# A change to a kernel

A Trainium2 kernel in Tile. Each change is traced through the code before it is run; then its result is given, and at the end why.

## The inputs

From the reference program:

~~~python
D_MODEL = 2048
BATCH = 1
SEQ = 256
DEPTH = 1
DEC_BATCH = 8
DEC_SEQ = 4
PAST_LEN = 2048
PAGE_SIZE = 128
N_META = 16
D_FF = 256 * ((8 * D_MODEL // 3 + 255) // 256)
W_POOL = D_MODEL // 2
W_SSM = D_MODEL // 2
POOL_WINDOWS = (2, 4, 8, 16)
N_POOL_GROUPS = len(POOL_WINDOWS)
POOL_GW = W_POOL // N_POOL_GROUPS
POOL_HIST = max(POOL_WINDOWS) - 1
SSM_GS = 16
N_SSM_GROUPS = W_SSM // SSM_GS
SSM_STATE = 64
W_IN = W_POOL + W_SSM + 2 * D_MODEL
RMS_EPS = 1e-6
kernel_name = "gated_pool_s5_macaron_decoder_step"
~~~

The reference program's inputs, by name, type and shape:

~~~text
x_prompt: float32 [1, 256, 2048]
x_sample: float32 [8, 4, 2048]
state_pool: float32 [1, 8, 15, 1024]
state_ssm_re: float32 [1, 8, 64, 64]
state_ssm_im: float32 [1, 8, 64, 64]
meta_tokens: float32 [16, 2048]
norm_ffn1: float32 [1, 2048]
ffn1_w_gate: float32 [1, 2048, 5632]
ffn1_w_up: float32 [1, 2048, 5632]
ffn1_w_down: float32 [1, 5632, 2048]
norm_mix: float32 [1, 2048]
w_in: float32 [1, 2048, 6144]
b_gate: float32 [1, 4096]
pool_w: float32 [1, 4, 256, 256]
pool_scale: float32 [1, 1024]
ssm_lambda_re: float32 [1, 64, 64]
ssm_lambda_im: float32 [1, 64, 64]
ssm_log_dt: float32 [1, 64]
ssm_b_re: float32 [1, 64, 64, 16]
ssm_b_im: float32 [1, 64, 64, 16]
ssm_c_re: float32 [1, 64, 16, 64]
ssm_c_im: float32 [1, 64, 16, 64]
ssm_d: float32 [1, 1024]
glu_w: float32 [1, 1024, 1024]
glu_b: float32 [1, 1024]
w_branch_a: float32 [1, 1024, 2048]
w_branch_b: float32 [1, 1024, 2048]
w_out: float32 [1, 2048, 2048]
norm_ffn2: float32 [1, 2048]
ffn2_w_gate: float32 [1, 2048, 5632]
ffn2_w_up: float32 [1, 2048, 5632]
ffn2_w_down: float32 [1, 5632, 2048]
final_norm: float32 [2048]
~~~

## The kernel

This version passes the check below. Parts that the changes do not touch are left out, as marked.

~~~python
import math
from contextlib import ExitStack
import concourse.bass as bass
import concourse.tile as tile
from concourse import mybir
from concourse.masks import make_identity
from concourse._compat import with_exitstack
F32 = mybir.dt.float32
F32R = mybir.dt.float32r
I32 = mybir.dt.int32
AF = mybir.ActivationFunctionType
ALU = mybir.AluOpType
PSUM = bass.MemoryType.PSUM
DRAM = bass.MemoryType.DRAM
P = 128
D = 2048
KD = D // P
DFF = 5632
NF = DFF // P
NMETA = 16
NPR = 256
NB = 8
NS = 4
NT = NMETA + NPR + NB * NS
NL = NT - NMETA
S0 = NMETA + NPR
EPS = 1e-6
FC = 4
KC = 4
AHEAD = 1
RAW = 4
SETRATE = 1.25
MIXRATE = 2.2
WP = 1024
KW = WP // P
HIST = 15
WINDOWS = (2, 4, 8, 16)
NJ = 32
JB = 2
NA = S0 // 16
NTV = 16 + NA
PAUSE = 2
FILL = 3
LAG = 6
BUFS = 6
KUFS = 6
MAGIC = 12582912.0
RSQRT_BITS = 1597463007.0 - 2147483648.0
TOK = [(0, 128), (128, 128), (256, 48)]
VROWS = {"norm_ffn1": (0, 16), "norm_mix": (16, 16), "norm_ffn2": (32, 16), "final_norm": (48, 16),
# ... lines 51 to 68 left out
def nm(g, s):
    g.uid += 1
    return f"{s}_{g.uid}"
def weight_order():
    def cols(name, c0, kd):
        return [(name, k0, KC, c0) for k0 in range(0, kd, KC)]
    def ffn_order(i):
        out = []
        down = lambda c: [(f"ffn{i}_w_down", c * FC, FC, q * 256) for q in range(8)]
        for p in range(NF // 2):
            out += cols(f"ffn{i}_w_gate", p * 256, KD) + cols(f"ffn{i}_w_up", p * 256, KD)
            if p >= 3 and p % 2 == 1:
                out += down((p - 3) // 2)
        return out + down(NF // FC - 1)
# ... lines 83 to 99 left out
class Weights:
    def __init__(self, g, pool):
        self.g, self.pool = g, pool
        self.order = weight_order()
        self.raw, self.parts = {}, {}
        self.loaded = self.nhi = self.nlo = self.used = 0
    def load(self):
        if self.loaded >= len(self.order):
            return
        g, i = self.g, self.loaded
        name, k0, kk, c0 = self.order[i]
        if name == "pool_w":
            src = g.I[name][0].rearrange("g (k p) c -> p (g k) c", p=P)[:, k0:k0 + kk]
        else:
            src = g.I[name][0][k0 * P:(k0 + kk) * P, c0:c0 + 256].rearrange("(k p) c -> p k c", p=P)
        self.raw[i] = self.pool.tile([P, KC, 256], F32, tag="raw", name=nm(g, "raw"), bufs=RAW)
        g.nc.sync.dma_start(self.raw[i], src)
        self.loaded += 1
    def high(self):
        i = self.nhi
        if i < len(self.order):
            hi = self.pool.tile([P, KC, 256], F32R, tag="whi", name=nm(self.g, "whi"), bufs=AHEAD + 2)
            self.g.nc.scalar.copy(hi, self.raw[i])
            self.parts[i] = hi
            self.nhi += 1
    def low(self):
        i = self.nlo
        if i < len(self.order):
            raw, hi = self.raw.pop(i), self.parts[i]
            lo = self.pool.tile([P, KC, 256], F32R, tag="wlo", name=nm(self.g, "wlo"), bufs=AHEAD + 2)
            self.g.nc.vector.tensor_tensor(lo, raw, hi.bitcast(F32), ALU.subtract)
            self.parts[i] = hi, lo
            self.nlo += 1
    def take(self, *key):
        i = self.used
        assert self.order[i] == key and self.nlo > i, (self.order[i], key)
        self.used += 1
        return self.parts.pop(i)
def setup(ctx, tc, I):
    g = Ctx()
    nc = tc.nc
    g.tc, g.nc, g.I = tc, nc, I
    g.uid = 0
    g.side, g.rate, g.owed, g.post, g.paused = None, 0, 0.0, [], False
    g.dram = ctx.enter_context(tc.tile_pool(name="dram", bufs=1, space=DRAM))
    g.const = ctx.enter_context(tc.tile_pool(name="const", bufs=1))
    g.w = Weights(g, ctx.enter_context(tc.tile_pool(name="wpool", bufs=2)))
    g.act = ctx.enter_context(tc.tile_pool(name="act", bufs=1))
    g.parts = {"X": (g.act, 2 * KD)}
    g.psum = ctx.enter_context(tc.tile_pool(name="psum", bufs=5, space=PSUM))
    g.psaux = ctx.enter_context(tc.tile_pool(name="psaux", bufs=3, space=PSUM))
    g.ident = g.const.tile([P, P], F32, name="ident")
    make_identity(nc, g.ident)
    g.ones = g.const.tile([P, P], F32, name="ones")
    nc.vector.memset(g.ones, 1.0)
    g.vec = g.const.tile([P, 120], F32, name="vec")
    g.hc = g.const.tile([P, NT + NTV + 2], F32, name="hc")
    g.isc = g.dram.tile([32, JB, NT], F32R, name="isc")
    return g
def load_vectors(g, pool):
    nc, I = g.nc, g.I
    vr = pool.tile([P, P], F32, name="vr")
    for name, (r0, n) in VROWS.items():
        src = I[name] if name == "final_norm" else I[name][0]
        nc.gpsimd.dma_start(vr[r0:r0 + n], src.rearrange("(k p) -> k p", p=P))
    nc.gpsimd.dma_start(g.hc, I["consts"])
    def turn(r0, n):
        ps = bank(g, "vt", aux=True)
        nc.tensor.transpose(ps[:, :n], vr[:n], g.ident[:n, :n])
        nc.vector.tensor_copy(g.vec[:, r0:n], ps[:, r0:n])
    return turn
def vcol(g, name, i):
    c = VROWS[name][0] + i
    return g.vec[:, c:c + 1]
def step(g):
# ... lines 175 to 179 left out
    while g.owed >= 1.0:
        g.owed -= 1.0
        got = next(g.side, None) if g.side is not None else None
        if got is None:
            g.side = None
        if got == PAUSE:
            g.rate, g.owed, g.paused = 0, 0.0, True
def flush(g):
    post, g.post = g.post, []
    for f in post:
        f()
def drain(g):
    while g.side is not None:
        if next(g.side, None) is None:
            g.side = None
def mm3(g, ps, wh, wl, x, start, stop):
    mm = g.nc.tensor.matmul
    mm(ps, wh, x[0], start=start, stop=False)
    mm(ps, wh, x[1], start=False, stop=False)
    mm(ps, wl, x[0], start=False, stop=stop)
def bank(g, name, aux=False):
    return (g.psaux if aux else g.psum).tile([P, 512], F32, tag="ps", name=nm(g, name))
def part(g, which, n):
    pool, bufs = g.parts[which]
    return pool.tile([P, NT], F32R, tag=which, name=nm(g, which), bufs=bufs)[:, :n]
def split(g, src, n, which, scale=None):
    nc = g.nc
    hi, lo = part(g, which, n), part(g, which, n)
    if scale is None:
        nc.scalar.copy(hi, src)
        nc.vector.tensor_tensor(lo, src, hi.bitcast(F32), ALU.subtract)
    else:
        nc.scalar.activation(hi, src, AF.Copy, scale=scale)
        nc.vector.scalar_tensor_tensor(lo, src, scale, hi.bitcast(F32), ALU.mult, ALU.subtract)
    return hi, lo
def splits(g, srcs, n, which):
    nc = g.nc
    out = [(part(g, which, n), part(g, which, n)) for _ in srcs]
    for (hi, lo), src in zip(out, srcs):
        nc.scalar.copy(hi, src)
    for (hi, lo), src in zip(out, srcs):
        nc.vector.tensor_tensor(lo, src, hi.bitcast(F32), ALU.subtract)
    return out
class Norm:
    def __init__(self, g, gain, n, which):
        self.g, self.gain, self.n, self.which = g, gain, n, which
        self.x = []
        self.acc = None
        self.sqs = []
        self.ss = self.r = None
        self.toks = [(0, P), (P, P), (n - P, P)]
    def add(self, xts, squares=True):
        g, n, nc = self.g, self.n, self.g.nc
        new = [(part(g, self.which, n), part(g, self.which, n)) for _ in xts]
        gain = [vcol(g, self.gain, len(self.x) + i) for i in range(len(xts))]
        for (hi, lo), xt, c in zip(new, xts, gain):
            nc.scalar.activation(hi, xt, AF.Copy, scale=c)
        if squares:
            self.summed()
            for xt in xts:
                self.square(xt)
        for (hi, lo), xt, c in zip(new, xts, gain):
            nc.vector.scalar_tensor_tensor(lo, xt, c, hi.bitcast(F32), ALU.mult, ALU.subtract)
        self.x.extend(new)
    def square(self, xt):
        g, n, nc = self.g, self.n, self.g.nc
        if self.acc is None:
            self.acc = g.act.tile([P, NT], F32, tag="acc", name=nm(g, "acc"))[:, :n]
            nc.scalar.activation(self.acc, xt, AF.Square)
        else:
            sq = g.act.tile([P, NT], F32, tag="sq", name=nm(g, "sq"), bufs=2)[:, :n]
            nc.scalar.activation(sq, xt, AF.Square)
            self.sqs.append(sq)
    def summed(self):
        for sq in self.sqs:
            self.g.nc.vector.tensor_tensor(self.acc, self.acc, sq, ALU.add)
        self.sqs.clear()
    def inverse(self):
        g, nc = self.g, self.g.nc
        y = g.act.tile([P, 3], F32, tag="rt", name=nm(g, "rt"))
        if self.ss is None:
            self.summed()
            ps = bank(g, "ss", aux=True)
            for i, (t0, tn) in enumerate(self.toks):
                nc.tensor.matmul(ps[:, 2 * i:2 * i + 2], self.acc[:, t0:t0 + tn], g.ones[:, :2], start=True, stop=True)
            rsqrt(g, y, ps[:, 0:6:2], [P, 3])
        else:
            nc.vector.tensor_reduce(y, self.ss, mybir.AxisListType.X, ALU.add)
            rsqrt(g, y, y, [P, 3])
        return y
    def begin(self):
        g = self.g
        y = self.inverse()
        self.dg = g.act.tile([P, 3, P], F32, tag="dg", name=nm(g, "dg"))
        g.nc.vector.tensor_tensor(self.dg, g.ident.unsqueeze(1).to_broadcast([P, 3, P]),
                                  y.unsqueeze(2).to_broadcast([P, 3, P]), ALU.mult)
    def spread(self):
        g = self.g
        pr = bank(g, "rb", aux=True)
        for i, (t0, tn) in enumerate(self.toks):
            g.nc.tensor.matmul(pr[:, t0:t0 + tn], g.ones, self.dg[:, i, :tn], start=True, stop=True)
        return pr[:, :self.n]
    def finish(self):
        self.r = self.g.act.tile([P, NT], F32, tag="rs_y", name=nm(self.g, "rs_y"), bufs=1)[:, :self.n]
        self.g.nc.vector.tensor_copy(self.r, self.spread())
    def scaled(self, xts, pool, pr):
        g, n, nc = self.g, self.n, self.g.nc
        held = None
        for m, xt in enumerate(list(xts) + [None]):
            if xt is not None:
                xn = pool.tile([P, NT], F32, tag="gs", name=nm(g, "xn"), bufs=2)[:, :n]
                nc.vector.scalar_tensor_tensor(xn, xt, vcol(g, self.gain, m), pr, ALU.mult, ALU.mult)
            if held is not None:
                nc.vector.tensor_tensor(held[1], held[2], held[0].bitcast(F32), ALU.subtract)
            if xt is not None:
                held = part(g, self.which, n), part(g, self.which, n), xn
                nc.scalar.copy(held[0], xn)
                self.x.append(held[:2])
                yield 1
def rsqrt(g, y, src, shape):
    V = g.nc.vector
    v, h, t = (g.act.tile(shape, F32, tag=f"rv{i}", name=nm(g, "rv")) for i in range(3))
    q = g.act.tile(shape, I32, tag="rq", name=nm(g, "rq"))
    V.tensor_scalar(v, src, 1.0 / D, EPS, ALU.mult, ALU.add)
    V.tensor_scalar(h, src, 0.5 / D, 0.5 * EPS, ALU.mult, ALU.add)
    V.tensor_scalar(q, v.bitcast(I32), -0.5, RSQRT_BITS, ALU.mult, ALU.add)
    cur = q.bitcast(F32)
    for _ in range(3):
        V.tensor_tensor(t, cur, cur, ALU.mult)
        V.tensor_tensor(t, t, h, ALU.mult)
        V.scalar_tensor_tensor(y, t, 1.5, cur, ALU.subtract, ALU.mult)
        cur = y
def load_x(g, tp, norm):
    nc, I = g.nc, g.I
    xp = I["x_prompt"][0]
    xs = I["x_sample"].rearrange("b s d -> (b s) d")
    Q = KC * P
    NQ = D // Q
    tks = []
    norm.ss = tp.tile([P, 3, NQ], F32, name="ss")
    nc.vector.memset(norm.ss, 1.0)
    rest = NT - 2 * P
    norm.toks = [(0, P), (P, P), (2 * P, rest)]
    def fetch(c):
        cs = slice(c * Q, (c + 1) * Q)
        tk = [tp.tile([P, Q], F32, tag=f"tok{i}", name=nm(g, "tok"), bufs=2) for i in range(3)]
        nc.sync.dma_start(tk[0][NMETA:], xp[0:P - NMETA, cs])
        nc.sync.dma_start(tk[0][:NMETA], I["meta_tokens"][:, cs])
        nc.sync.dma_start(tk[1], xp[P - NMETA:2 * P - NMETA, cs])
        nc.sync.dma_start(tk[2][:NMETA], xp[2 * P - NMETA:, cs])
        nc.sync.dma_start(tk[2][NMETA:rest], xs[:, cs])
        tks.append(tk)
    def turn(c):
        tk = tks[c]
        pss = []
        for f in range(KC):
            ps = bank(g, "tx", aux=f % 4 != 3)
            for t, (t0, tn) in zip(tk, norm.toks):
                nc.tensor.transpose(ps[:, t0:t0 + tn], t[:tn, f * P:(f + 1) * P], g.ident[:tn, :tn])
            pss.append(ps[:, :NT])
            norm.add([pss[f]], False)
            nc.vector.tensor_copy(g.x[c * KC + f], pss[f])
        for i, t in enumerate(tk):
            tn = P if i < 2 else rest
            sq = tp.tile([P, Q], F32, tag="sqt", name=nm(g, "sqt"), bufs=1)
            nc.scalar.activation(sq[:tn], t[:tn], AF.Square, accum_out=norm.ss[:tn, i, c:c + 1])
    return fetch, turn
def proj(g, name, c0, xs, n, kd, before=None):
    ps = [bank(g, "pj")[:, :n] for _ in range(2)]
    for k0 in range(0, kd, KC):
        if before is not None:
            before(k0 // KC)
        wh, wl = g.w.take(name, k0, KC, c0)
        for kk in range(KC):
            k = k0 + kk
            for f in range(2):
                fs = slice(f * P, (f + 1) * P)
                mm3(g, ps[f], wh[:, kk, fs], wl[:, kk, fs], xs[k], k == 0, k == kd - 1)
        step(g)
    return ps
def ffn(g, pool, norm, i, hpart, done, before=None):
    nc, n = g.nc, norm.n
    h = []
    nchunk = NF // FC
    def gate_up(p):
        gs = []
        pg = proj(g, f"ffn{i}_w_gate", p * 256, norm.x, n, KD, before if p == 0 else None)
        if p == 0:
            norm.begin()
        def gated():
            if norm.r is None:
                norm.finish()
            for ps in pg:
                t = pool.tile([P, NT], F32, tag="gs", name=nm(g, "gs"), bufs=2)[:, :n]
                nc.vector.tensor_tensor(t, ps, norm.r, ALU.mult)
                nc.scalar.activation(t, t, AF.Silu)
                gs.append(t)
        g.post.append(gated)
        pu = proj(g, f"ffn{i}_w_up", p * 256, norm.x, n, KD)
        def upped():
            us = [pool.tile([P, NT], F32, tag="us", name=nm(g, "us"), bufs=2)[:, :n] for _ in range(2)]
            for f in range(2):
                nc.vector.tensor_tensor(us[f], pu[f], norm.r, ALU.mult)
            for f in range(2):
                nc.vector.tensor_tensor(us[f], us[f], gs[f], ALU.mult)
            h.extend(splits(g, us, n, hpart))
        g.post.append(upped)
        if p == 0 and before is not None:
            g.started()
    def added(m, ps):
        xm = g.x[m][:, NT - n:]
        nc.vector.scalar_tensor_tensor(xm, ps, 0.5, xm, ALU.mult, ALU.add)
    def down(c):
        for q in range(8):
            wh, wl = g.w.take(f"ffn{i}_w_down", c * FC, FC, q * 256)
            pss = []
            for dd in range(2):
                ds_ = slice(dd * P, (dd + 1) * P)
                ps = bank(g, "dn")[:, :n]
                for kk in range(FC):
                    mm3(g, ps, wh[:, kk, ds_], wl[:, kk, ds_], h[c * FC + kk], kk == 0, kk == FC - 1)
                pss.append(ps)
            def out(m=q * 2, pss=pss):
                for dd in range(2):
                    added(m + dd, pss[dd])
                if c == nchunk - 1:
                    done(m)
            step(g)
            g.post.append(out)
    for p in range(NF // 2):
        gate_up(p)
        if p >= 3 and p % 2 == 1:
            down((p - 3) // 2)
    down(nchunk - 1)
def dexp(g, pool, dst, src):
    nc = g.nc
    shape = [P, NJ]
    a, n, q, rd = (pool.tile(shape, F32, tag=f"ex{i}", name=nm(g, "ex")) for i in range(4))
    ni = pool.tile(shape, I32, tag="exi", name=nm(g, "exi"))
# ... lines 419 to 430 left out
def ssm_setup(g):
    nc, I, tc = g.nc, g.I, g.tc
    V = nc.vector
    tt, ts_, stt = V.tensor_tensor, V.tensor_scalar, V.scalar_tensor_tensor
    C = g.const
    g.rdec = C.tile([P, NJ], F32, name="rdec")
    g.clhs = [C.tile([P, NJ, 32], F32, name=f"clhs{i}") for i in range(3)]
    g.esc = [g.dram.tile([P, 3, JB, NT], F32, name=f"esc{b}") for b in range(NJ // JB)]
    g.bsc = [g.dram.tile([P, 3 * JB, P], F32R, name=f"bsc{b}") for b in range(NJ // JB)]
    tv = g.hc[:, NT:NT + NTV]
    with ExitStack() as cs_:
        sp = cs_.enter_context(tc.tile_pool(name="ssmset", bufs=1))
        T = lambda name, shape, **k: sp.tile(shape, F32, name=nm(g, name), tag=name, **k)
        pr = T("pr", [96, P])
# ... lines 445 to 448 left out
        for _ in range(3):
            yield 1
        V.tensor_copy(pr[64:96].rearrange("j (a p) -> j a p", a=2), ld[64:96].unsqueeze(2).to_broadcast([32, 2, 64]))
        ps = bank(g, "pt", aux=True)
# ... lines 453 to 475 left out
        sp = c1.enter_context(tc.tile_pool(name="ssmtab", bufs=1))
        T = lambda name, shape, **k: sp.tile(shape, F32, name=nm(g, name), tag=name, **k)
        Tr, Ti = T("Tr", [P, NJ, NTV]), T("Ti", [P, NJ, NTV])
        HJ = NJ // 2
# ... lines 480 to 569 left out
        sp = cs_.enter_context(tc.tile_pool(name="ssmmat", bufs=1))
        T = lambda name, shape, **k: sp.tile(shape, F32, name=nm(g, name), tag=name, **k)
# ... lines 572 to 597 left out
        SB = [P, NJ, 16]
        bb = [T(f"bb{i}", SB) for i in range(2)]
        for i, name in enumerate(("ssm_b_re", "ssm_b_im")):
            nc.gpsimd.dma_start(bb[i], I[name][0].rearrange("(j a) p c -> (a p) j c", a=2))
        bc = lambda t: t.unsqueeze(2).to_broadcast(SB)
# ... lines 603 to 605 left out
        tt(m2, bb[1], bc(ci), ALU.mult)
        tt(bx[0], m1, m2, ALU.subtract)
        yield 1
        tt(m1, bb[0], bc(ci), ALU.mult)
# ... lines 610 to 614 left out
        cs = [T(f"cs{i}", [P, 8, 64]) for i in range(3)]
        for i, name in enumerate(("ssm_c_im", "ssm_c_re")):
            nc.gpsimd.dma_start(cs[2 - i], I[name][0].rearrange("(i g) c p -> (g c) i p", i=8))
        tt(cs[0], cs[1], cs[2], ALU.subtract)
        yield 1
        cx = [T(f"cx{i}", [P, 8, 2, 64]) for i in range(3)]
# ... lines 621 to 624 left out
        G = 4
        bds = {}
        def spread(h, i):
            if i == 0:
                bds[h] = T("bd", [P, G, 3, P], bufs=2)
                nc.gpsimd.memset(bds[h], 0.0)
            hj = slice(h * G, (h + 1) * G)
            bv = bds[h][:, :, i, :96].rearrange("p j (r a c) -> p j r a c", r=3, a=2)
            for a in range(2):
                for r in range(3):
                    nc.scalar.copy(bv[a * 64:(a + 1) * 64, :, r, a], bx[i][a * 64:(a + 1) * 64, hj])
            for r in range(2):
                nc.scalar.copy(bds[h][:, :, i, 96 + r * NB:96 + (r + 1) * NB], ah[i][:, :, hj].rearrange("p b j -> p j b"))
        def turned(h, q, jj, bl):
            ps = bank(g, "bt", aux=True)
            for i in range(3):
                nc.tensor.transpose(ps[:, i * P:(i + 1) * P], bds[h][:, q * JB + jj, i], g.ident)
            b3 = bl[:, jj * 3:jj * 3 + 3].rearrange("p i s -> p (i s)")
            nc.scalar.copy(b3, ps[:, :3 * P])
            tt(b3[64:96 + NB], ps[64:96 + NB, :3 * P], b3[64:96 + NB].bitcast(F32), ALU.subtract)
        ind = T("ind", [32, NT])
        nc.gpsimd.dma_start(ind, I["starts"])
        indr = sp.tile([32, JB, NT], F32R, name="indr")
        for h in range(NJ // G + 1):
# ... lines 649 to 653 left out
            if h < NJ // G:
                for i in range(3):
                    spread(h, i)
                    yield 1
            if h >= 1:
                for q in range(G // JB):
                    bl = sp.tile([P, 3 * JB, P], F32R, name=nm(g, "bl"), tag="bl", bufs=2)
# ... lines 661 to 664 left out
        for i in range(3):
            for q in range(2):
# ... lines 667 to 669 left out
                nc.scalar.activation(g.clhs[i][:, q * 16:(q + 1) * 16].rearrange("p j c -> p (j c)"), ps,
                                     AF.Copy, scale=-1.0 if i == 1 else 1.0)
                yield 1
class Scan:
    def __init__(self, g, sp, usc, stk):
        self.g, self.sp, self.usc, self.up = g, sp, usc, stk
        self.st = g.mix.tile([P, 2, NB + 1, NJ], F32, name="states")
        self.stk = [sp.tile([P, JB, NT], F32R, name=f"stk{i}") for i in range(2)]
        for t in self.stk:
            g.nc.gpsimd.dma_start(t[96:], g.isc)
        self.sparts = []
        self.yps = {}
    def tile(self, name, bufs):
        return self.sp.tile([P, JB, NT], F32, tag=name, name=nm(self.g, name), bufs=bufs)
    def load(self, sb):
        g, sp, nc = self.g, self.sp, self.g.nc
        i, half = divmod(sb, 4 // JB)
        ee = sp.tile([P, 3, JB, NT], F32, tag="ee", name=nm(g, "ee"), bufs=2)
        bl = sp.tile([P, 3 * JB, P], F32R, tag="bl", name=nm(g, "bl"), bufs=1)
        nc.gpsimd.dma_start(self.stk[sb % 2][:96], self.up[i][half * JB:(half + 1) * JB].rearrange("j r t -> r j t"))
        nc.gpsimd.dma_start(bl, g.bsc[sb])
        nc.gpsimd.dma_start(ee, g.esc[sb])
        if half == 0:
            self.u = sp.tile([P, NL], F32, tag="u", name=nm(g, "u"), bufs=2)
            nc.gpsimd.dma_start(self.u, self.usc[i])
        return dict(ee=ee, bl=bl, bu={}, u=self.u)
    def into(self, sb, s, k):
        ri, jj = ((2, 0), (2, 1), (1, 0), (1, 1), (0, 0), (0, 1))[k]
        if jj == 0:
            s["bu"][ri] = self.tile("bu", BUFS)
        ps = bank(self.g, "bu", aux=True)[:, :NT]
        self.g.nc.tensor.matmul(ps, s["bl"][:, jj * 3 + ri], self.stk[sb % 2][:, jj], start=True, stop=True)
        self.g.nc.scalar.copy(s["bu"][ri][:, jj], ps)
    def outof(self, sb, s):
        g = self.g
        i, half = divmod(sb, 4 // JB)
        if half == 0:
            self.yps[i] = bank(g, "yps", aux=True)[:, :NL]
        for jj in range(JB):
            o = (half * JB + jj) * 32
            for k, h in enumerate((2, 1, 0)):
                g.nc.tensor.matmul(self.yps[i][o:o + 32], g.clhs[h][:, sb * JB + jj], s["k"][h][:, jj, NMETA:],
                                   start=k == 0, stop=k == 2)
    def act(self, i, u):
        g, nc = self.g, self.g.nc
        y = g.act.tile([P, NT], F32, tag="acc", name=nm(g, "gy"))[:, :NL]
        w = g.act.tile([P, NT], F32, tag="rs_y", name=nm(g, "gw"))[:, :NL]
        nc.vector.scalar_tensor_tensor(y, u, vcol(g, "ssm_d", i), self.yps[i], ALU.mult, ALU.add)
        nc.scalar.activation(w, y, AF.Square)
        yield 1
        nc.vector.scalar_tensor_tensor(w, w, 1.0 / 0.044715, y, ALU.add, ALU.mult)
        nc.scalar.activation(w, w, AF.Sigmoid, scale=2.0 * 0.044715 * math.sqrt(2.0 / math.pi))
        yield 1
        nc.vector.tensor_tensor(y, y, w, ALU.mult)
        self.sparts.append(split(g, y, NL, "Y"))
        yield 1
    def rows(self, sb, s):
        g, nc = self.g, self.g.nc
        tt = nc.vector.tensor_tensor
        scan = lambda o, f, x: nc.vector.tensor_tensor_scan(fl(o), fl(f), fl(x), 0.0, ALU.mult, ALU.add)
        fl = lambda x: x.rearrange("p j t -> p (j t)")
        L = lambda x: x[:, :, NMETA:]
# ... lines 732 to 734 left out
        d0 = self.tile("d0", 1)
# ... lines 736 to 738 left out
        k1, k3, k2 = (self.tile("kk", KUFS) for _ in range(3))
# ... lines 740 to 742 left out
        def states():
            for ri, h in enumerate((k2, k3)):
                tt(self.st[:, ri, :, js].rearrange("p k j -> p j k"), k1[:, :, S0 - 1::NS], h[:, :, S0 - 1::NS],
                   ALU.subtract)
        return [lambda: tt(k1, bs, er, ALU.mult),
                lambda: tt(k3, bi, ed, ALU.mult),
                lambda: tt(k3, k1, k3, ALU.subtract),
                lambda: scan(gr, d0, k3),
                lambda: tt(k2, br, es, ALU.mult),
                lambda: tt(k2, k1, k2, ALU.subtract),
                lambda: scan(gi, d0, k2),
                lambda: tt(L(bs), L(gr), L(gi), ALU.add),
# ... lines 755 to 758 left out
    def run(self):
# ... lines 760 to 767 left out
        for sb in range(nb):
            cur = nxt
            rows = self.rows(sb, cur)
            nxt = self.load(sb + 1) if sb + 1 < nb else None
            for n, row in enumerate(rows):
                row()
                if nxt is not None and 5 <= n < 11:
                    self.into(sb + 1, nxt, n - 5)
                if prev is not None and n == 3:
                    self.outof(sb - 1, prev)
                    if sb % (4 // JB) == 0:
                        acts = self.act((sb - 1) // (4 // JB), prev["u"])
                yield 1
                if acts is not None and n >= 6 and next(acts, None) is None:
                    acts = None
            prev = cur
        self.outof(nb - 1, prev)
        yield 1
        yield from self.act(KW - 1, prev["u"])
    def store(self, O, sp):
        g, nc = self.g, self.g.nc
        for ri in range(2):
# ... lines 790 to 792 left out
            for c0, cn, dst in ((0, NJ, pm), (NJ, P, sm[0:P]), (NJ + P, P, sm[P:2 * P])):
                ps = bank(g, "so", aux=True)
                nc.tensor.transpose(ps[:cn, :P], src[:, c0:c0 + cn], g.ident)
                so = sp.tile([P, P], F32, tag="so", name=nm(g, "so"), bufs=2)
                nc.scalar.copy(so[:cn], ps[:cn, :P])
                nc.gpsimd.dma_start(dst, so[:cn])
                yield 1
class Pool:
    def __init__(self, g, O):
        self.g, self.O = g, O
        pool, bufs = g.parts["Y"]
        T = lambda: pool.tile([P, NT], F32, tag="Y", name=nm(g, "pt"), bufs=bufs)
        self.u, self.d = [T(), T()], T()
        self.s = [T(), T()]
        LE = HIST + NS
        cut = lambda t, k: t[:, k * NB * LE:(k + 1) * NB * LE].rearrange("p (b t) -> p b t", t=LE)
        t1, t2 = T(), T()
        self.e, self.f = [cut(t1, 0), cut(t1, 1)], [cut(t2, 0), cut(t2, 1)]
        self.LE = LE
    def fetch(self, p):
        g = self.g
        self.hist = g.mix.tile([NB * HIST, 2 * P], F32, tag="hist", name=nm(g, "hist"), bufs=1)
        src = g.I["state_pool"][0].rearrange("b t w -> (b t) w")
        g.nc.gpsimd.dma_start(self.hist, src[:, p * 2 * P:(p + 1) * 2 * P])
    def turn(self, p):
        g, n = self.g, NB * HIST
        th = bank(g, "ph", aux=True)
        for f in range(2):
            g.nc.tensor.transpose(th[:, f * n:(f + 1) * n], self.hist[:, f * P:(f + 1) * P], g.ident[:n, :n])
        for f in range(2):
            g.nc.scalar.copy(self.e[f][:, :, :HIST], th[:, f * n:(f + 1) * n].rearrange("p (b t) -> p b t", t=HIST))
    def tiles(self, p, pss, out):
        g, nc = self.g, self.g.nc
        for u, e, ps in zip(self.u, self.e, pss):
            nc.scalar.copy(u, ps)
            nc.scalar.copy(e[:, :, HIST:], ps[:, S0:].rearrange("p (b s) -> p b s", s=NS))
        for f in range(2):
            out.append(self.means(WINDOWS[p], self.u[f], self.e[f]))
        g.post.append(lambda: self.keep(p))
    def means(self, w, u, e):
        g, LE = self.g, self.LE
        tt, stt = g.nc.vector.tensor_tensor, g.nc.vector.scalar_tensor_tensor
        d = self.d[:, :NL]
        s, es, k, a = u, e, 1, 0
        while k < w:
            s2, e2 = self.s[a], self.f[a]
            tt(s2[:, 2 * k - 1:S0], s[:, 2 * k - 1:S0], s[:, k - 1:S0 - k], ALU.add)
            tt(e2[:, :, 2 * k - 1:], es[:, :, 2 * k - 1:], es[:, :, k - 1:LE - k], ALU.add)
            s, es, k, a = s2, e2, 2 * k, a ^ 1
        stt(d[:, :NPR], s[:, NMETA:S0], 1.0 / w, u[:, NMETA:S0], ALU.mult, ALU.subtract)
        stt(d[:, NPR:].rearrange("p (b s) -> p b s", s=NS), es[:, :, HIST:], 1.0 / w, e[:, :, HIST:],
            ALU.mult, ALU.subtract)
        return split(g, d, NL, "Y")
    def keep(self, p):
        g, nc, O = self.g, self.g.nc, self.O
        nt = NT - (S0 - HIST)
        tp = bank(g, "po", aux=True)
        for f in range(2):
            nc.tensor.transpose(tp[:nt, f * P:(f + 1) * P], self.u[f][:, S0 - HIST:], g.ident)
        up = g.mix.tile([nt, 2 * P], F32, tag="up", name=nm(g, "up"), bufs=1)
        nc.scalar.copy(up, tp[:nt, :2 * P])
        cs = slice(p * 2 * P, (p + 1) * 2 * P)
        nc.gpsimd.dma_start(O[2][0, 0, :, cs], up[:HIST])
        nc.gpsimd.dma_start(O[3][0, :, HIST - NS:, cs], up[HIST:])
def mixer(g, norm, O, ps0):
    nc = g.nc
    live = [(a[:, NMETA:], b[:, NMETA:]) for a, b in norm.x]
    msc = [g.dram.tile([P, NL], F32, name=f"msc{m}") for m in range(KD)]
    gsc = [g.dram.tile([P, NL], F32, name=f"gsc{m}") for m in range(KD)]
    usc, stks, merged = [], [], []
    Z = lambda: g.act.tile([P, NT], F32, tag="sq", name=nm(g, "z"), bufs=2)[:, :NL]
    def u_in(i, ps):
        u = Z_(i)
        nc.scalar.copy(u, ps[:, NMETA:])
        hi, lo = uparts[i % 2]
        nc.scalar.copy(hi, ps)
        nc.vector.tensor_tensor(lo, ps, hi.bitcast(F32), ALU.subtract)
        uk = g.dram.tile([P, NL], F32, name=nm(g, "usc"))
        nc.sync.dma_start(uk, u)
        stk = g.dram.tile([4, 96, NT], F32R, name=nm(g, "stk"))
        for k, x in enumerate((hi, lo, hi)):
            nc.gpsimd.dma_start(stk[:, k * 32:(k + 1) * 32], x)
        usc.append(uk)
        stks.append(stk)
    Z_ = lambda i: Z()
    def gate(ps, c):
        z = Z()
        nc.scalar.activation(z, ps, AF.Sigmoid, bias=vcol(g, "b_gate", c))
        return z
    with ExitStack() as cm:
        g.mix = cm.enter_context(g.tc.tile_pool(name="mix", bufs=1))
        with ExitStack() as cs:
            sp = cs.enter_context(g.tc.tile_pool(name="scan", bufs=1))
            scan = Scan(g, sp, usc, stks)
            pool = Pool(g, O)
            uparts = [(part(g, "Y", NT), part(g, "Y", NT)) for _ in range(2)]
            for p in range(KW // 2):
                ps = proj(g, "w_in", WP + p * 256, norm.x, NT, KD) if p else ps0
                g.post += [lambda i=2 * p + f, q=ps[f]: u_in(i, q) for f in range(2)]
                if p == 0:
                    g.side, g.rate = scan.run(), MIXRATE
                    g.owed = -LAG * MIXRATE
            dparts, aparts = [], []
            for p in range(KW // 2):
                pool.fetch(p)
                ps = proj(g, "w_in", p * 256, norm.x, NT, KD, lambda c, p=p: pool.turn(p) if c == 3 else None)
                g.post.append(lambda p=p, ps=ps: pool.tiles(p, ps, dparts))
            flush(g)
            nc.gpsimd.dma_start(O[3][0, :, :HIST - NS], g.I["state_pool"][0, :, NS:])
            for q in range(4):
                if q % 2 == 0:
                    wh, wl = g.w.take("pool_w", 2 * q, 4, 0)
                for f in range(2):
                    ps = bank(g, "pw")[:, :NL]
                    for k in range(2):
                        fs = slice(f * P, (f + 1) * P)
                        kk = 2 * (q % 2) + k
                        mm3(g, ps, wh[:, kk, fs], wl[:, kk, fs], dparts[2 * q + k], k == 0, k == 1)
                    g.post.append(lambda i=2 * q + f, ps=ps: aparts.append(
                        split(g, ps, NL, "Y", vcol(g, "pool_scale", i))))
                if q % 2:
                    step(g)
            for p in range(KD // 2):
                pg = proj(g, "w_in", 2 * WP + p * 256, live, NL, KD)
                z = []
                g.post.append(lambda: z.extend(gate(pg[f], 2 * p + f) for f in range(2)))
                pa = proj(g, "w_branch_a", p * 256, aparts, NL, KW)
                def gated(p=p, z=z, pa=pa):
                    for f in range(2):
                        nc.vector.tensor_tensor(z[f], pa[f], z[f], ALU.mult)
                        nc.sync.dma_start(msc[2 * p + f], z[f])
                g.post.append(gated)
            for p in range(KD // 2):
                pg = proj(g, "w_in", 2 * WP + D + p * 256, live, NL, KD)
                def gated(p=p, pg=pg):
                    for f in range(2):
                        nc.sync.dma_start(gsc[2 * p + f], gate(pg[f], KD + 2 * p + f))
                g.post.append(gated)
            flush(g)
            drain(g)
        mixb = cm.enter_context(g.tc.tile_pool(name="mixb", bufs=1))
        g.side, g.rate = scan.store(O, mixb), 0.5
        s2 = []
        for p in range(KW // 2):
            ps = proj(g, "glu_w", p * 256, scan.sparts, NL, KW)
            def glu(p=p, ps=ps):
                z, y = [Z() for _ in range(2)], [mixb.tile([P, NL], F32, tag="y", name=nm(g, "y"), bufs=2) for _ in range(2)]
                for f in range(2):
                    m = 2 * p + f
                    hi, lo = scan.sparts[m]
                    nc.scalar.activation(z[f], ps[f], AF.Sigmoid, bias=vcol(g, "glu_b", m))
                    nc.vector.tensor_tensor(y[f], hi.bitcast(F32), lo.bitcast(F32), ALU.add)
                for f in range(2):
                    nc.vector.tensor_tensor(y[f], y[f], z[f], ALU.mult)
                s2.extend(splits(g, y, NL, "Y"))
            g.post.append(glu)
        for p in range(KD // 2):
            T = lambda name: mixb.tile([P, NL], F32, tag=name, name=nm(g, name), bufs=4)
            zm = []
            for f in range(2):
                z, ma = T("zb"), T("ma")
                nc.gpsimd.dma_start(z, gsc[2 * p + f])
                nc.gpsimd.dma_start(ma, msc[2 * p + f])
                zm.append((z, ma))
            ps = proj(g, "w_branch_b", p * 256, s2, NL, KW)
            def merge(ps=ps, zm=zm):
                for f, (z, ma) in enumerate(zm):
                    nc.vector.tensor_tensor(z, ps[f], z, ALU.mult)
                    nc.vector.tensor_tensor(z, z, ma, ALU.add)
                merged.extend(splits(g, [z for z, _ in zm], NL, "X"))
            g.post.append(merge)
        flush(g)
    return merged
def final(g, ctx, O):
    nc = g.nc
    yp = ctx.enter_context(g.tc.tile_pool(name="yout", bufs=1))
    norm = Norm(g, "final_norm", NL, "Y")
    toks = norm.toks
    ys = [yp.tile([P, D], F32, name=f"y{i}") for i in range(3)]
    held = []
    def turn(m, four):
        pss = []
        for i, (t0, tn) in enumerate(toks):
            ps = bank(g, "ty", aux=True)
            for q in range(4):
                nc.tensor.transpose(ps[:, q * P:(q + 1) * P], four[q][:, t0:t0 + tn], g.ident)
            pss.append(ps)
        return pss
    def keep(m, four):
        for i, ps in enumerate(turn(m, four)):
            eng = nc.vector.tensor_copy if i == 1 else nc.scalar.copy
            eng(ys[i][:, m * P:(m + 4) * P], ps)
    def done(m):
        norm.summed()
        for k in (m, m + 1):
            norm.square(g.x[k][:, NMETA:])
        for k in (m, m + 1):
            xg = yp.tile([P, NL], F32, tag="xg", name=nm(g, "xg"), bufs=8)
            nc.scalar.activation(xg, g.x[k][:, NMETA:], AF.Copy, scale=vcol(g, "final_norm", k))
            held.append(xg)
        if m % 4 == 2 and m < KD - 2:
            g.post.append(lambda four=list(held): keep(m - 2, four))
            held.clear()
    def close():
        norm.summed()
        r = norm.inverse()
        pss = turn(KD - 4, held)
        c1 = (KD - 4) * P
        cut = NPR + NB * NS - 2 * P
        dst = (O[0][0, 0:P], O[0][0, P:2 * P], O[1].rearrange("b s d -> (b s) d"))
        own = (0, 0, P - cut)
        scale = ((nc.vector, 0), (nc.scalar, 1), (nc.vector, 2))
        for eng, i in scale:
            for y, src, cols in ((ys[i][:, :c1], ys[i][:, :c1], slice(0, c1)),
                                 (ys[i][:, c1:], pss[i], slice(c1, D))):
                if eng is nc.vector:
                    nc.vector.tensor_scalar(y, src, r[:, i:i + 1], None, ALU.mult)
                else:
                    nc.scalar.activation(y, src, AF.Copy, scale=r[:, i:i + 1])
                (nc.sync if i != 1 else nc.scalar).dma_start(dst[i][:, cols], y[own[i]:])
    return done, close
def body(ctx, tc, I, O):
# ... lines 1015 to 1017 left out
    n1 = Norm(g, "norm_ffn1", NT, "X")
    n2 = Norm(g, "norm_mix", NT, "X")
    xsc = [g.dram.tile([P, NL], F32, name=f"xsc{m}") for m in range(KD)]
    with ExitStack() as c1:
        xpool = c1.enter_context(tc.tile_pool(name="xp1", bufs=1))
        fpool = c1.enter_context(tc.tile_pool(name="ffn1", bufs=1))
        g.parts["H"] = (fpool, 4 * FC)
        g.x = [xpool.tile([P, NT], F32, tag="x", name=f"x{m}", bufs=KD) for m in range(KD)]
        ct = ExitStack()
        tp = ct.enter_context(tc.tile_pool(name="tok", bufs=1))
        warm = tp.tile([P, 1], F32, name="warm")
# ... lines 1029 to 1041 left out
                fetch(2)
                g.w.load()
                fetch(3)
                g.w.load()
                turn(1)
                g.w.high()
                g.w.low()
            elif c + 1 < 4:
                turn(c + 1)
            if c == 3:
                vturn(16, 120)
        def started():
            ct.close()
            g.side, g.rate = ssm_setup(g), SETRATE
        def done(m):
            n2.summed()
            for k in (m, m + 1):
                n2.square(g.x[k])
                nc.gpsimd.dma_start(xsc[k], g.x[k][:, NMETA:])
        g.started = started
        ffn(g, fpool, n1, 1, "H", done, before)
        flush(g)
        g.rate = 0
        while not g.paused and next(g.side) != PAUSE:
            pass
        for _ in range(FILL):
            next(g.side)
        n2.begin()
        drain(g)
        pr = n2.spread()
        more = n2.scaled(g.x, fpool, pr)
        ps0 = proj(g, "w_in", WP, n2.x, NT, KD, lambda c: [next(more, None) for _ in range(2 * KC if c == 0 else KC)])
    ypool = ctx.enter_context(tc.tile_pool(name="acty", bufs=1))
    g.parts["Y"] = (ypool, 2 * KD)
    merged = mixer(g, n2, O, ps0)
    with ExitStack() as c2:
        xpool = c2.enter_context(tc.tile_pool(name="xp2", bufs=1))
        fpool = c2.enter_context(tc.tile_pool(name="ffn2", bufs=1))
        n3 = Norm(g, "norm_ffn2", NL, "Y")
        g.x = [xpool.tile([P, NT], F32, tag="x", name=f"xx{m}", bufs=KD) for m in range(KD)]
        for m in range(KD):
            nc.gpsimd.dma_start(g.x[m][:, NMETA:], xsc[m])
        for p in range(KD // 2):
            ps = proj(g, "w_out", p * 256, merged, NL, KD)
            def out(p=p, ps=ps):
                xs = [g.x[2 * p + f][:, NMETA:] for f in range(2)]
                for f in range(2):
                    nc.vector.tensor_tensor(xs[f], ps[f], xs[f], ALU.add)
                n3.add(xs)
            g.post.append(out)
        done, close = final(g, c2, O)
        ffn(g, fpool, n3, 2, "X", done)
        flush(g)
        flush(g)
        close()
INS = ["x_prompt", "x_sample", "state_pool", "state_ssm_re", "state_ssm_im", "meta_tokens",
       "norm_ffn1", "ffn1_w_gate", "ffn1_w_up", "ffn1_w_down", "norm_mix", "w_in", "b_gate", "pool_w",
       "pool_scale", "ssm_lambda_re", "ssm_lambda_im", "ssm_log_dt", "ssm_b_re", "ssm_b_im", "ssm_c_re",
       "ssm_c_im", "ssm_d", "glu_w", "glu_b", "w_branch_a", "w_branch_b", "w_out", "norm_ffn2",
       "ffn2_w_gate", "ffn2_w_up", "ffn2_w_down", "final_norm"]
OUTS = [(1, NPR, D), (NB, NS, D), (1, 1, HIST, WP), (1, NB, HIST, WP),
        (1, 1, 64, 64), (1, 1, 64, 64), (1, NB, 64, 64), (1, NB, 64, 64)]
def kernel(**inputs):
# ... lines 1105 to 1110 left out
    I = {n: nc.dram_tensor(f"in_{n}", a.shape, mybir.dt.from_np(a.dtype), kind="ExternalInput").ap()
         for n, a in arrays.items()}
    O = [nc.dram_tensor(f"out_{i}", s, F32, kind="ExternalOutput").ap() for i, s in enumerate(OUTS)]
# ... lines 1114 to 1118 left out
~~~

## The check

Each version is built for the chip and then run in the instruction-level simulator with its race detector on. The run must end, and the outputs must be finite and agree with the reference within bounds. A version can fail by a data race, a semaphore race, a deadlock, NaN or inf, wrong values, a read of memory that it has not written, or a refusal by the build. The simulator fills memory that was never written with NaN and refuses most reads of bytes that still belong to an earlier tile. Tile gives a tile its slot at its first write; tiles of one tag take their slots in the order in which the code first writes them, while other ready work may be reordered; a deadlock over slots is found when the kernel is built.

## Change 1, to the kernel above

~~~diff
--- before.py
+++ after.py
@@ -282,20 +282,6 @@
     def finish(self):
         self.r = self.g.act.tile([P, NT], F32, tag="rs_y", name=nm(self.g, "rs_y"), bufs=1)[:, :self.n]
         self.g.nc.vector.tensor_copy(self.r, self.spread())
-    def scaled(self, xts, pool, pr):
-        g, n, nc = self.g, self.n, self.g.nc
-        held = None
-        for m, xt in enumerate(list(xts) + [None]):
-            if xt is not None:
-                xn = pool.tile([P, NT], F32, tag="gs", name=nm(g, "xn"), bufs=2)[:, :n]
-                nc.vector.scalar_tensor_tensor(xn, xt, vcol(g, self.gain, m), pr, ALU.mult, ALU.mult)
-            if held is not None:
-                nc.vector.tensor_tensor(held[1], held[2], held[0].bitcast(F32), ALU.subtract)
-            if xt is not None:
-                held = part(g, self.which, n), part(g, self.which, n), xn
-                nc.scalar.copy(held[0], xn)
-                self.x.append(held[:2])
-                yield 1
 def rsqrt(g, y, src, shape):
     V = g.nc.vector
     v, h, t = (g.act.tile(shape, F32, tag=f"rv{i}", name=nm(g, "rv")) for i in range(3))
@@ -713,7 +699,7 @@
     def act(self, i, u):
         g, nc = self.g, self.g.nc
         y = g.act.tile([P, NT], F32, tag="acc", name=nm(g, "gy"))[:, :NL]
-        w = g.act.tile([P, NT], F32, tag="rs_y", name=nm(g, "gw"))[:, :NL]
+        w = g.act.tile([P, NT], F32, tag="gw", name=nm(g, "gw"))[:, :NL]
         nc.vector.scalar_tensor_tensor(y, u, vcol(g, "ssm_d", i), self.yps[i], ALU.mult, ALU.add)
         nc.scalar.activation(w, y, AF.Square)
         yield 1
@@ -821,11 +807,12 @@
             g.nc.tensor.transpose(th[:, f * n:(f + 1) * n], self.hist[:, f * P:(f + 1) * P], g.ident[:n, :n])
         for f in range(2):
             g.nc.scalar.copy(self.e[f][:, :, :HIST], th[:, f * n:(f + 1) * n].rearrange("p (b t) -> p b t", t=HIST))
-    def tiles(self, p, pss, out):
+    def tiles(self, p, pss, r, out):
         g, nc = self.g, self.g.nc
-        for u, e, ps in zip(self.u, self.e, pss):
-            nc.scalar.copy(u, ps)
-            nc.scalar.copy(e[:, :, HIST:], ps[:, S0:].rearrange("p (b s) -> p b s", s=NS))
+        for u, ps in zip(self.u, pss):
+            nc.vector.tensor_tensor(u, ps, r, ALU.mult)
+        for u, e in zip(self.u, self.e):
+            nc.scalar.copy(e[:, :, HIST:], u[:, S0:].rearrange("p (b s) -> p b s", s=NS))
         for f in range(2):
             out.append(self.means(WINDOWS[p], self.u[f], self.e[f]))
         g.post.append(lambda: self.keep(p))
@@ -860,24 +847,26 @@
     msc = [g.dram.tile([P, NL], F32, name=f"msc{m}") for m in range(KD)]
     gsc = [g.dram.tile([P, NL], F32, name=f"gsc{m}") for m in range(KD)]
     usc, stks, merged = [], [], []
-    Z = lambda: g.act.tile([P, NT], F32, tag="sq", name=nm(g, "z"), bufs=2)[:, :NL]
+    Z = lambda: g.act.tile([P, NT], F32, tag="sq", name=nm(g, "z"), bufs=2)
     def u_in(i, ps):
-        u = Z_(i)
-        nc.scalar.copy(u, ps[:, NMETA:])
+        if norm.r is None:
+            norm.finish()
+        u = Z()
+        nc.vector.tensor_tensor(u, ps, norm.r, ALU.mult)
         hi, lo = uparts[i % 2]
-        nc.scalar.copy(hi, ps)
-        nc.vector.tensor_tensor(lo, ps, hi.bitcast(F32), ALU.subtract)
+        nc.scalar.copy(hi, u)
+        nc.vector.tensor_tensor(lo, u, hi.bitcast(F32), ALU.subtract)
         uk = g.dram.tile([P, NL], F32, name=nm(g, "usc"))
-        nc.sync.dma_start(uk, u)
+        nc.sync.dma_start(uk, u[:, NMETA:])
         stk = g.dram.tile([4, 96, NT], F32R, name=nm(g, "stk"))
         for k, x in enumerate((hi, lo, hi)):
             nc.gpsimd.dma_start(stk[:, k * 32:(k + 1) * 32], x)
         usc.append(uk)
         stks.append(stk)
-    Z_ = lambda i: Z()
     def gate(ps, c):
-        z = Z()
-        nc.scalar.activation(z, ps, AF.Sigmoid, bias=vcol(g, "b_gate", c))
+        z = Z()[:, :NL]
+        nc.vector.tensor_tensor(z, ps, norm.r[:, NMETA:], ALU.mult)
+        nc.scalar.activation(z, z, AF.Sigmoid, bias=vcol(g, "b_gate", c))
         return z
     with ExitStack() as cm:
         g.mix = cm.enter_context(g.tc.tile_pool(name="mix", bufs=1))
@@ -896,7 +885,7 @@
             for p in range(KW // 2):
                 pool.fetch(p)
                 ps = proj(g, "w_in", p * 256, norm.x, NT, KD, lambda c, p=p: pool.turn(p) if c == 3 else None)
-                g.post.append(lambda p=p, ps=ps: pool.tiles(p, ps, dparts))
+                g.post.append(lambda p=p, ps=ps: pool.tiles(p, ps, norm.r, dparts))
             flush(g)
             nc.gpsimd.dma_start(O[3][0, :, :HIST - NS], g.I["state_pool"][0, :, NS:])
             for q in range(4):
@@ -936,7 +925,7 @@
         for p in range(KW // 2):
             ps = proj(g, "glu_w", p * 256, scan.sparts, NL, KW)
             def glu(p=p, ps=ps):
-                z, y = [Z() for _ in range(2)], [mixb.tile([P, NL], F32, tag="y", name=nm(g, "y"), bufs=2) for _ in range(2)]
+                z, y = [Z()[:, :NL] for _ in range(2)], [mixb.tile([P, NL], F32, tag="y", name=nm(g, "y"), bufs=2) for _ in range(2)]
                 for f in range(2):
                     m = 2 * p + f
                     hi, lo = scan.sparts[m]
@@ -1054,9 +1043,8 @@
             ct.close()
             g.side, g.rate = ssm_setup(g), SETRATE
         def done(m):
-            n2.summed()
+            n2.add(g.x[m:m + 2])
             for k in (m, m + 1):
-                n2.square(g.x[k])
                 nc.gpsimd.dma_start(xsc[k], g.x[k][:, NMETA:])
         g.started = started
         ffn(g, fpool, n1, 1, "H", done, before)
@@ -1066,11 +1054,9 @@
             pass
         for _ in range(FILL):
             next(g.side)
+        drain(g)
+        ps0 = proj(g, "w_in", WP, n2.x, NT, KD)
         n2.begin()
-        drain(g)
-        pr = n2.spread()
-        more = n2.scaled(g.x, fpool, pr)
-        ps0 = proj(g, "w_in", WP, n2.x, NT, KD, lambda c: [next(more, None) for _ in range(2 * KC if c == 0 else KC)])
     ypool = ctx.enter_context(tc.tile_pool(name="acty", bufs=1))
     g.parts["Y"] = (ypool, 2 * KD)
     merged = mixer(g, n2, O, ps0)
~~~

### Trace

1. Hunks in order.
   - `Norm.scaled` is removed; it used `fpool` tag "gs" and tag "X".
   - In `Scan.act`, `w` moves from `g.act` tag "rs_y" to a new tag "gw", one slot of 304*4 = 1216 B.
   - `Pool.tiles` takes `r`. `u` becomes `ps * r` on VectorE, and `e` is copied from `u[:, S0:]`.
   - `Z` returns the full `[P, NT]` tile. `u_in` may call `norm.finish()`, scales by `norm.r`, and splits and stores `u`. `gate` scales by `norm.r[:, NMETA:]` before the Sigmoid.
   - The pool post passes `norm.r`, and `glu` slices `Z()`.
   - `done` in `body` calls `n2.add(g.x[m:m+2])`.
   - `drain`, then `proj` into `ps0` with no `before`, then `n2.begin()`.

2. Removal of `scaled`. Its caller was `more = n2.scaled(...)`, and both go. It appended 16 pairs to `n2.x`; who fills them now? `n2.add` ends in `self.x.extend(new)`. The final chunk c=10 calls `done(m)` for m = 0, 2, ..., 14, giving 8*2 = 16 pairs, all before the `flush(g)` that follows `ffn`. The gain index is `len(self.x) + i`: 0,1 at m=0, 8,9 at m=8, 14,15 at m=14. These match the rows of `g.x`, and `vturn(16, 120)` wrote the norm_mix columns earlier.

3. Slots of tag "X". There are 2*KD = 32, and `n1.x` holds all 32. `n2.add` writes four new ones per call. Can they wait forever? The last readers of `n1.x` are the gate and up matmuls of p = 21. `down(9)` and then `down(10)` follow in the code, and only `down(10)` posts `done`. So every old "X" tile has its last read before the first new write. After m=14, exactly 32 are in use. `merged` takes "X" only in the w_branch_b posts, after all uses of `live` and `norm.x`.

4. Squares. `add` runs the hi activations, `summed()`, the two squares, then the lo subtractions. At m=0, `acc` is made from x0 and one "sq" from x1. At m=2, `summed` adds that one and two new ones are written. At m=14, two are left pending. Tag "sq" has 2 slots. The pending pair stays until `begin` -> `inverse` -> `summed`. Between m=14 and `begin` the printed code contains only the side generator and `proj`. `Z` is first called in `u_in`, after `begin`. Each x tile is final when it is squared, since `added` for dd = 0 and 1 precedes `done(m)`. No cycle over "sq" or "acc" appears. The left-out part of `ssm_setup` shows no use of `g.act` in its printed lines, which use `sp`.

5. Moved `begin`. `inverse` reads `acc` through three matmuls with toks (0,128), (128,128), (176,128). Columns 176:304 make up the third slice. `rsqrt` reads a 6-column strided PSUM view, with one PSUM input per instruction. `dg` is held by `g.act`, so it outlives `c1`. The ss bank is aux and its reads are short. `drain` has ended the side before this, so no other aux bank is held by an open generator.

6. `finish`, first called in `u_in(0, ps0[0])`. `spread` writes pr columns 0:128, 128:256 and 176:304, each with start=True. The third overlaps columns 176:256 of the second. The Trainium skill's PSUM page says that a first matmul clears bits and not data, and overwrites the columns that it writes. Tokens 176:256 therefore get their own value a second time, and columns 0:176 keep theirs. The copy into `norm.r` covers 304 columns.

7. Lifetime of "rs_y", one slot. `n1.r` is last read in `upped` for p=21, well before. `n2.r` lives from `u_in(0)` to the last `gate` post of the second gate loop. Would any "rs_y" write fall between? The one that did, `w` in `Scan.act`, now has tag "gw". `Scan.act` runs from the side generator during exactly this span, so the retag removes the cycle that would otherwise have appeared. The next "rs_y" is `n3.finish` in ffn2, after the final read. The left-out lines of `rows` and `run` cannot be checked; the printed ones allocate through `self.tile`.

8. Is `norm.r` ever None at a use? The posts of p=0 are two `u_in` calls, ahead of every pool and gate post in list order. The pool lambda evaluates `norm.r` when called, not when made. `gate` runs later still. The body of `step` is left out, but the post list itself preserves this order.

9. Algebra. `ps` is [channel, token], and `r` is equal on all partitions and varies by token. W^T(gain*x)*r equals W^T(gain*x*r). Every use of the norm_mix result must carry one factor:
   - SSM input: `u_in` multiplies once, and hi/lo and `usc` come from the scaled `u`.
   - Pool: `tiles` multiplies once, and `keep` transposes the scaled `u`.
   - Gates a and b: `gate` multiplies once, with token offset NMETA matching `live`.
   - `w_branch_a`, `glu_w` and `w_branch_b` consume already scaled data and get no factor.

   The bias stays inside the Sigmoid after scaling. The splits keep the same relative accuracy, and ffn already scales its projections this way.

10. Shapes. `u` is [P,304], `ps` [P,304], `norm.r` [P,304]; hi and lo are [P,304]. `u[:, NMETA:]` is 288 wide against `uk` [P,288]. In `gate`, `z` is 288, `ps` is 288 and r is 288. In `tiles`, `u[:, 272:]` gives 32 columns = 8*4, matching `e[:, :, 15:]`. VectorE takes one PSUM operand and one from SBUF, which is legal, and all outputs are SBUF. `glu` slices both `Z` tiles to 288.

11. Hazard in `tiles`. `u` is reused for each p; its next VectorE write must follow `keep(p)`'s transposes and the copies into `e`. All are tracked tile accesses, and `keep` is posted before the next `tiles`. `e` columns 15: are now written from SBUF after `u`, before `means` reads them.

12. Space in the scan phase, bytes per partition. const 15296, wpool 40960, act 38912+1216+2432+1216+1216+1536+160 = 46688, Y 38912, mix 4352. Printed scan tiles: 4864+14592+3072+2304+14592+14592+2432 = 56448. Sum 202656 against about 208 KiB, so about 10,200 are left. Unseen tiles of `rows` could use some of that. The ssm setup total cannot be formed from the printed lines; its growth is 1216 B.

13. PSUM banks. `ps0` holds 2 of 5 main banks while the next proj takes 2. `u_in` frees them after one VectorE read each, where ScalarE and VectorE both read them before. `finish` needs one aux bank before the scan takes its own, since `g.owed` starts at -13.2.

14. Weighing. No fault was found. The riskiest new access is the long-lived `norm.r` in the single "rs_y" slot, read by `u_in`, `tiles` and `gate` while `Scan.act` runs; `tag="gw"` closes it. What remains is space in left-out parts, with growth of 1216 B. The forecast is that the version passes.

Verdict before the run: it passes the check (chance of passing: 88 in 100).

### Result

The version passed the check.

## Why change 1 passed

A near version deadlocked:

~~~text
DeadlockException: Deadlock detected!
Tile gw_1768_11731 (needed by I-11733, InstActivation from kernel.py::704) is waiting for a slot of tag 'acc' of pool 'act' (bufs=1); all of that tag's slots are held by gy_1767_11730.
Tile bu_1780_11789 (needed by I-11790, InstMatmult from kernel.py::687) is waiting for a slot of tag 'ps' of pool 'psaux' (bufs=3); all of that tag's slots are held by bu_1770_11736, bu_1771_11742, po_1773_11771.
Tile raw_1795_11876 (needed by I-11877, InstDMACopy from kernel.py::116) is waiting for a slot of tag 'raw' of pool 'wpool' (bufs=4); all of that tag's slots are held by raw_1753_11657, raw_1766_11728, raw_1776_11780, raw_1784_11826.
[cut]
~~~

From that version to this one:

~~~diff
--- before.py
+++ after.py
@@ -700,5 +700,5 @@
         g, nc = self.g, self.g.nc
         y = g.act.tile([P, NT], F32, tag="acc", name=nm(g, "gy"))[:, :NL]
-        w = g.act.tile([P, NT], F32, tag="acc", name=nm(g, "gw"))[:, :NL]
+        w = g.act.tile([P, NT], F32, tag="gw", name=nm(g, "gw"))[:, :NL]
         nc.vector.scalar_tensor_tensor(y, u, vcol(g, "ssm_d", i), self.yps[i], ALU.mult, ALU.add)
         nc.scalar.activation(w, y, AF.Square)
~~~

The easiest place to break is `Scan.act`, where `y` and `w` are alive together. `y` takes the single slot of tag "acc". `w` is first written by `nc.scalar.activation(w, y, AF.Square)`. `y` is still needed by `w, w, 1.0 / 0.044715, y`, by `tensor_tensor(y, y, w, ALU.mult)` and by the split. The slot of `y` can therefore be released only after `w` exists. `tag="gw"` gives `w` its own slot.

The near version put `w` in "acc". Its message names the pair: `gw_1768_11731`, needed by the activation I-11733, waits for tag 'acc' (bufs=1), held by `gy_1767_11730`. That cycle does not depend on schedule. The waits for a 'ps' slot and a 'raw' slot are likely its consequences; the message does not say so.

The old tag "rs_y" would no longer be a free choice. Before the change `n2` never called `finish()`, so no `norm.r` held that slot during the scan. Now `norm.r` holds it from the first `u_in` to the last `gate`, while the scan's side work is interleaved. Leaving `w` there was not run.

The values hold because each projection of the unscaled `norm.x` gets the factor once, in `u_in`, `tiles` or `gate`. The rule is the stated one: a tile gets its slot at its first write and waits while live tiles hold all slots of its tag. The code and the message supply the rest.

On a chip. No chip run of this version is shown, and a pass in the simulator leaves that open.

The trace in hindsight. The forecast was right. Step 7 decided it: it found that `norm.r` now occupies "rs_y" and that `tag="gw"` keeps `w` out. It did not test the other one-slot tile in `act`, `y` in "acc", which is the pair the near version's run names, so the reasons are partly complete. One phrase in step 7 is false: "during exactly this span". The scan starts late through `g.owed = -LAG * MIXRATE`, so the spans are not shown to coincide. Step 2 is also wrong in saying that all 16 pairs exist before the `flush(g)` that follows `ffn`: in `down` the last `out` is posted after the last `step(g)`, so `done(14)` runs inside that flush, which is still before `proj` and `n2.begin()`. The sum 202656 in step 12 recounts correctly. Steps 7, 8 and 12 leaned on left-out parts of `run`, `rows` and `step`; the pass settles that space and slots suffice.

To carry over. When a change makes a tile such as `norm.r` live long in a one-slot tag, move the users of that tag that are first written during its life to a tag whose live tiles do not depend on them, and check also the tiles alive in the same function, as `y` in "acc" is beside `w`.
